# A change to a kernel

A Trainium2 kernel in raw Bass. Each change is traced through the code before it is run; then its result is given, and at the end why.

## The inputs

From the reference program:

~~~python
D_MODEL = 1024
BATCH = 1
SEQ = 256
DEPTH = 4
DEC_BATCH = 8
DEC_SEQ = 16
PAST_LEN = 256
CHUNK = 64
N_MIXERS = 3
N_FOX = (DEPTH + 2) // 3
N_HGRN = (DEPTH + 1) // 3
N_POOL = DEPTH // 3
FOX_HEADS = 16
FOX_HEAD_DIM = D_MODEL // FOX_HEADS
Q_BLOCK = 128
HGRN_HEADS = 8
HGRN_DK = D_MODEL // HGRN_HEADS
HGRN_DV = D_MODEL // HGRN_HEADS
POOL_WINDOWS = (2, 4, 8, 16)
POOL_GROUP = D_MODEL // len(POOL_WINDOWS)
POOL_HIST = max(POOL_WINDOWS) - 1
FFN_HIDDEN = ((8 * D_MODEL + 3 * 256 - 1) // (3 * 256)) * 256
ALPHA = (2 * DEPTH) ** 0.25
BETA = (8 * DEPTH) ** -0.25
LN_EPS = 1e-5
RMS_EPS = 1e-6
kernel_name = 'hybrid_fox_hgrn2_pool_streaming_step'
_drawn_inputs = setup_inputs
def setup_inputs(seed: int = 0) -> dict:
    key = jax.random.key(seed)
    ks = jax.random.split(key, 20)
    nrm = lambda k, shape, s: s * jax.random.normal(k, shape, jnp.float32)
    return {
        'x_prompt': nrm(ks[0], (BATCH, SEQ, D_MODEL), 1.0),
        'x_sample': nrm(ks[1], (DEC_BATCH, DEC_SEQ, D_MODEL), 1.0),
        'cache_fox_k': nrm(ks[2], (N_FOX, DEC_BATCH, PAST_LEN, FOX_HEADS, FOX_HEAD_DIM), 1.0),
        'cache_fox_v': nrm(ks[3], (N_FOX, DEC_BATCH, PAST_LEN, FOX_HEADS, FOX_HEAD_DIM), 1.0),
        'cache_fox_lf': jax.nn.log_sigmoid(3.0 + jax.random.normal(ks[4], (N_FOX, DEC_BATCH, PAST_LEN, FOX_HEADS), jnp.float32)),
        'state_hgrn': nrm(ks[5], (N_HGRN, DEC_BATCH, HGRN_HEADS, HGRN_DK, HGRN_DV), 0.3),
        'cache_pool': nrm(ks[6], (N_POOL, DEC_BATCH, POOL_HIST, D_MODEL), 1.0),
        'w_fox_in': nrm(ks[7], (N_FOX, D_MODEL, 3 * D_MODEL + FOX_HEADS), D_MODEL ** -0.5),
        'b_fox_f': 1.0 + 5.0 * jax.random.uniform(ks[8], (N_FOX, FOX_HEADS), jnp.float32),
        'w_fox_out': nrm(ks[9], (N_FOX, D_MODEL, D_MODEL), BETA * D_MODEL ** -0.5),
        'w_hgrn_in': nrm(ks[10], (N_HGRN, D_MODEL, 4 * D_MODEL), D_MODEL ** -0.5),
        'hgrn_lb': nrm(ks[11], (DEPTH, HGRN_HEADS * HGRN_DK), 1.0),
        'hgrn_norm_g': 1.0 + nrm(ks[12], (N_HGRN, HGRN_DV), 0.1),
        'w_hgrn_out': nrm(ks[13], (N_HGRN, D_MODEL, D_MODEL), BETA * D_MODEL ** -0.5),
        'w_pool': nrm(ks[14], (N_POOL, len(POOL_WINDOWS), POOL_GROUP, POOL_GROUP), BETA * POOL_GROUP ** -0.5),
        'pool_scale': 1.0 + nrm(ks[15], (N_POOL, D_MODEL), 0.1),
        'w_ffn_in': nrm(ks[16], (DEPTH, D_MODEL, 2 * FFN_HIDDEN), D_MODEL ** -0.5),
        'w_ffn_out': nrm(ks[17], (DEPTH, FFN_HIDDEN, D_MODEL), BETA * FFN_HIDDEN ** -0.5),
        'ln_g': 1.0 + nrm(ks[18], (DEPTH, 2, D_MODEL), 0.1),
        'ln_b': nrm(ks[19], (DEPTH, 2, D_MODEL), 0.05),
    }
def setup_inputs(seed=0):
    import zlib
    import numpy as np
    out = dict(_drawn_inputs(seed))
    spreads = {}
    factors = {'cache_fox_lf': 4.432, 'state_hgrn': 4.258, 'hgrn_norm_g': 3.907}
    for name, (base, spread) in spreads.items():
        noise = np.random.default_rng([zlib.crc32(name.encode()), seed]).standard_normal(out[name].shape)
        drawn = base * np.exp(spread * noise) if base else spread * noise
        out[name] = __import__('jax').numpy.asarray(drawn.astype(out[name].dtype))
    for name, factor in factors.items():
        out[name] = (out[name] * factor).astype(out[name].dtype)
    return out
~~~

## The kernel

This version passes the check below. Parts that the changes do not touch are left out, as marked.

~~~python
from contextlib import ExitStack
import concourse.bass as bass
from concourse import mybir
F32 = mybir.dt.float32
F32R = mybir.dt.float32r
I32 = mybir.dt.int32
ALU = mybir.AluOpType
ACT = mybir.ActivationFunctionType
AX_X = mybir.AxisListType.X
D = 1024
P = 128
KD = D // P
SEQ, DB, DT, PAST = 256, 8, 16, 256
NTOK = 3
T = NTOK * P
DEPTH = 4
KINDS = ("fox", "hgrn", "pool")
HEADS, HD = 16, 64
# ... lines 19 to 22 left out
ALPHA = (2 * DEPTH) ** 0.25
SCALE = HD ** -0.5
LN_EPS, RMS_EPS = 1e-5, 1e-6
MASKED = -1e30
NEWTON = 3
RSQRT = 3 + 3 * NEWTON
RSTD = 3
# ... lines 30 to 35 stand in the diff
LCOLS = [T if 2 * m <= DT else SEQ for m in LEVELS]
LOFF = [sum(LCOLS[:n]) for n in range(len(LEVELS))]
LALL = sum(LCOLS)
TILE_LEVELS = (7, 7, 4)
CROWS = 64 + DT
LAID = 17
KV = 3
def phase_starts():
    starts, n = [], 0
    for i in range(DEPTH):
# ... lines 46 to 56 left out
def trunk_program(nc, x_prompt, x_sample, cache_fox_k, cache_fox_v, cache_fox_lf, state_hgrn, cache_pool,
# ... lines 58 to 63 left out
    LN_LAST = 2 * DEPTH - 1
    with ExitStack() as ctx:
        place = {}
        def sb(name, shape, offset, dt=F32):
            size = 4
            for s in shape[1:]:
                size *= s
            size = -(-size // 32) * 32
            place[name] = offset + size
            return nc.alloc_sbuf_tensor_at(name, shape, dt, offset=offset)
        def after(name):
            return place[name]
# ... lines 76 to 78 left out
        w_raw = sb("w_raw", [P, RING, 2 * WCOLS], base)
        w_lo = sb("w_lo", [P, RING, 2 * WCOLS], base, F32R)
        w_hi = sb("w_hi", [P, RING, 2 * WCOLS], after("w_lo"), F32R)
        x_tok = sb("x_tok", [P, NTOK, D], after("w_hi"))
        gb = sb("gb", [P, 2, D], after("x_tok"))
        ident = sb("ident", [P, P], after("gb"))
        causal = sb("causal", [P, P], after("ident"))
        ident_r = sb("ident_r", [P, P], after("causal"), F32R)
        causal_r = sb("causal_r", [P, P], after("ident_r"), F32R)
        fold = sb("fold", [P, 4, DT], after("causal_r"))
        half = sb("half", [P, 2], after("fold"))
        own = sb("own", [P, 2, HD], after("half"))
        lbT = sb("lbT", [P, KD, DEPTH], after("own"))
        lb_col = sb("lb_col", [P, KD], after("lbT"))
# ... lines 93 to 99 stand in the diff
        eps = sb("eps", [P, 1], after("lnv"))
        warm = sb("warm", [P, 1], after("eps"))
        var = sb("var", [P, NTOK], after("warm"))
        nt = sb("nt", [P, NTOK], after("var"))
        xT_hi = sb("xT_hi", [P, KD, T], after("nt"), F32R)
        xT_lo = sb("xT_lo", [P, KD, T], after("xT_hi"), F32R)
        qT = sb("qT", [P, KD, T], after("xT_lo"))
# ... lines 107 to 125 left out
        k_c = sb("k_c", [P, KV, 2, WCOLS], after("rcp"))
        v_c = sb("v_c", [P, KV, 2, WCOLS], after("k_c"))
# ... lines 128 to 180 left out
        ysc = sb("ysc", [P, 2, WCOLS], after("zq"))
        for name, end in place.items():
            assert end <= nc.sbuf_usable_end, (name, end, nc.sbuf_usable_end)
        lb_rows = sb("lb_rows", [DEPTH, D], u0)
        ps = ctx.enter_context(nc.psum_tensor("ps", [P, 8, 512], F32))
        raw_loaded = [sem(f"raw_loaded{n}") for n in range(RING)]
        hi_ready = sem("hi_ready")
        lo_ready = sem("lo_ready")
        unit_used = sem("unit_used")
# ... lines 190 to 198 left out
        gb_loaded = sem("gb_loaded")
        eps_set = sem("eps_set")
        def marks(prefix, turns, counts, skipped=()):
            sems = {k: sem(f"{prefix}_{k}") for k in counts}
            return [{k: (sems[k], sum(c for m in range(n) if (k, m) not in skipped)) for k, c in counts.items()}
                    for n in range(turns)]
# ... lines 205 to 212 stand in the diff
        fox_layers = [i for i in range(DEPTH) if KINDS[i % 3] == "fox"]
        FOX = dict(zip(fox_layers, marks("fox", len(fox_layers), {
            "wf_in": 16, "bf_in": 16, "lfc_in": 16, "wf_hi": 1, "wf_lo": 1, "q_a": 1, "q_d": 1, "k_a": 1, "k_d": 1, "v_a": 1, "v_d": 1, "fproj": 1,
            "z": 1, "zma": 2, "ze": 1, "zl": 1, "lf": 1, "cT": 5, "cT_ev": 5, "kT_done": KD, "kT_a": KD,
            "ones": 1, "c": 1 + DB, "laid": LAID, "c_hi": 2, "c_lo": 2,
            **{k: HEADS for k in ("scores", "nmax", "exp", "rcp", "pT", "pT_ev", "o", "o_ev")},
# ... lines 219 to 224 left out
        HGR = {i: {k: (sem(f"hgrn_{k}"), 0) for k in (
# ... lines 226 to 228 left out
            for i in range(DEPTH) if KINDS[i % 3] == "hgrn"}
        POOL = {i: {k: (sem(f"pool_{k}"), 0) for k in (
            "in", "consts", "hist_T", "hist_ev", "ext", "w", "z", "hi", "lo", "ysc", "stored")}
            for i in range(DEPTH) if KINDS[i % 3] == "pool"}
# ... lines 233 to 235 left out
        S_BANK, PT_BANK, O_BANK, KT_BANKS, SS_BANK, SPT_BANK = (0, 1), 2, 3, 4, 6, 7
# ... lines 237 to 253 left out
        def _(sync):
            def load(m, parts):
                if m >= RING:
                    sync.wait_ge(unit_used, m - RING + 1)
                for kk in range(2):
                    dst, src = parts(kk)
                    sync.dma_start(dst, src).then_inc(raw_loaded[m % RING], 16)
            def square(w, m, u, cols):
                slot = m % RING
                rows = w.rearrange("(u kk p) n -> u kk p n", kk=2, p=P)
                load(m, lambda kk: (w_raw[:, slot, kk * WCOLS:(kk + 1) * WCOLS], rows[u, kk, :, cols:cols + WCOLS]))
            def chunks(w, m0, n):
                for c in range(n):
                    for u in range(CU):
                        square(w, m0 + CU * c + u, u, c * WCOLS)
            sync.dma_start(x_tok[:, 0:2, :], x_prompt.rearrange("b (a p) d -> p (b a) d", p=P)).then_inc(x_loaded, 16)
            sync.dma_start(x_tok[:, 2, :], x_sample.rearrange("b t d -> (b t) d")).then_inc(x_loaded, 16)
            for i in range(DEPTH):
# ... lines 272 to 275 left out
                elif kind == "hgrn":
                    chunks(w_hgrn_in[j], s["mix"], 8)
                    chunks(w_hgrn_out[j], s["out"], 2)
                else:
                    for u in range(2):
                        m = s["out"] + u
                        load(m, lambda kk: (
                            w_raw[:, m % RING, kk * WCOLS:(kk + 1) * WCOLS].rearrange("p (g c) -> p g c", g=2),
                            w_pool[j, 2 * u:2 * u + 2, kk * P:(kk + 1) * P, :].rearrange("g p c -> p g c")))
                up = w_ffn_in[i].rearrange("(u kk p) (a n) -> u kk p a n", kk=2, p=P, a=2)
                for c in range(CF):
                    for u in range(CU):
                        m = s["up"] + CU * c + u
                        load(m, lambda kk: (
                            w_raw[:, m % RING, kk * WCOLS:(kk + 1) * WCOLS].rearrange("p (a n) -> p a n", a=2),
                            up[u, kk, :, :, c * 256:(c + 1) * 256]))
                for h in range(2):
                    for u in range(CF):
                        square(w_ffn_out[i], s["down"] + h * CF + u, u, h * WCOLS)
        @block.scalar
        def _(act):
            def w_hi_of(m):
                if m >= UNITS:
                    return
                slot = m % RING
                act.wait_ge(raw_loaded[slot], 32 * (m // RING + 1))
                if m >= RING:
                    act.wait_ge(unit_used, m - RING + 1)
                nc.scalar.activation(w_hi[:, slot, :], w_raw[:, slot, :], ACT.Copy).then_inc(hi_ready, 1)
            def ahead(m0):
                for u in range(CU):
                    w_hi_of(m0 + RING + u)
            def transposed(done, hi, width=T):
                for k in range(KD):
                    act.wait_ge(*at(done, k + 1))
                    nc.scalar.activation(xT_hi[:, k, 0:width], ps[:, k, 0:width], ACT.Copy).then_inc(hi[0], 1)
            def transposed_tile(n, t):
                for hf in range(2):
                    act.wait_ge(*at(TR[n]["done"], 2 * t + hf + 1))
                    nc.scalar.activation(xT_hi[:, 4 * hf:4 * hf + 4, t * P:(t + 1) * P], turned(n, t, hf)[1],
                                         ACT.Copy).then_inc(TR[n]["hi"][0], 1)
            def rstd_of(n, t):
                ln = LN[n]
                act.wait_ge(*at(ln["aggr"], t + 1))
                nc.scalar.activation(lnv[:, t, 0:1], mv[:, t, 1:2], ACT.Ln, bias=eps[:, 0:1]).then_inc(ln["log"][0], 1)
                act.wait_ge(*at(ln["log"], t + 1))
                nc.scalar.activation(rstd[:, t:t + 1], lnv[:, t, 0:1], ACT.Exp, scale=-0.5).then_inc(ln["exp"][0], 1)
            def normed_x(n):
                for t in range(NTOK):
                    rstd_of(n, t)
                    if n < LN_LAST:
                        transposed_tile(n + 1, t)
            def log_exp_table():
                nc.scalar.preload_act_table_set("natural_log_exp_and_others")
            def ffn(i):
                f, m0 = FFN[i], START[i]["up"]
                for c in range(CF):
                    k, b0 = c % 2, 4 * ((c + 1) % 2)
                    ahead(m0 + CU * c)
                    act.wait_ge(unit_used, m0 + CU * (c + 1))
                    if c >= 2:
                        act.wait_ge(*at(f["h32"], c - 1))
# ... lines 338 to 341 left out
                for u in range(2 * CF - TAIL):
                    w_hi_of(START[i]["down"] + u + RING)
            def last_w_hi(start, units):
                for u in range(2 * units - TAIL, 2 * units):
                    w_hi_of(start + u + RING)
            def fox(i, j):
                f, m0 = FOX[i], START[i]["mix"]
                for u in range(6 * CU):
                    w_hi_of(m0 + u + RING)
                    if u == CU - 1:
                        act.wait_ge(unit_used, m0 + CU)
                        for e in range(2):
                            rows = slice(HD * e, HD * e + HD)
# ... lines 355 to 370 left out
                    if u == 3 * CU - 1:
                        act.wait_ge(unit_used, m0 + 3 * CU)
                        nc.scalar.activation(kv_tok[:, 0, :, 0:WCOLS], ps[:, 0:3, :], ACT.Copy).then_inc(f["k_a"][0], 1)
                    if u == 5 * CU - 1:
                        act.wait_ge(unit_used, m0 + 5 * CU)
                        nc.scalar.activation(kv_tok[:, 1, :, 0:WCOLS], ps[:, 0:3, :], ACT.Copy).then_inc(f["v_a"][0], 1)
                for n in range(HEADS + 2):
# ... lines 378 to 397 left out
                    if n < HEADS:
                        act.wait_ge(*at(f["nmax"], n + 1))
                        for q, lo, hi in ((0, 0, P), (1, P, T)):
                            ins = nc.scalar.activation(p_p[:, n % 2, lo:hi], ps[:, S_BANK[n % 2], lo:hi], ACT.Exp,
                                                       bias=nmx[:, n % 2, q:q + 1], accum_out=rs[:, n % 2, q:q + 1])
                        ins.then_inc(f["exp"][0], 1)
# ... lines 404 to 406 left out
                for u in range(2 * CU - TAIL):
                    w_hi_of(START[i]["out"] + u + RING)
            def hgrn(i, j):
                f, m0 = HGR[i], START[i]["mix"]
                for c in range(8):
# ... lines 412 to 414 left out
                    h4 = slice(4 * (c % 2), 4 * (c % 2) + 4)
                    cols = slice(WCOLS * (c % 2), WCOLS * (c % 2) + WCOLS)
                    if c < 2:
                        nc.scalar.activation(qT[:, h4, :], ps[:, b0:b0 + 4, 0:T], ACT.Silu).then_inc(f["ev"][0], 1)
                    elif c < 4:
# ... lines 420 to 422 left out
                    elif c < 6:
                        nc.scalar.activation(vg[:, 0, :, cols], ps[:, b0:b0 + 3, :], ACT.Copy).then_inc(f["ev"][0], 1)
                    else:
                        nc.scalar.activation(vg[:, 1, :, cols], ps[:, b0:b0 + 3, :], ACT.Silu).then_inc(f["ev"][0], 1)
# ... lines 427 to 453 left out
                for u in range(2 * CU - TAIL):
                    w_hi_of(START[i]["out"] + u + RING)
            def pool(i, j):
                f = POOL[i]
                for t in range(NTOK):
                    rstd_of(2 * i - 1, t)
# ... lines 460 to 465 left out
                    for hf in range(2):
                        ks = slice(4 * hf, 4 * hf + 4)
# ... lines 468 to 479 left out
                for u in range(2):
                    w_hi_of(START[i]["out"] + RING + u)
            for u in range(RING):
# ... lines 483 to 489 left out
            for i in range(DEPTH):
# ... lines 491 to 497 left out
                elif i % 3 == 1:
# ... lines 499 to 501 left out
                if i + 1 == DEPTH or KINDS[(i + 1) % 3] != "pool":
# ... lines 503 to 505 left out
        def _(dve):
            V = nc.vector
            def w_lo_of(m):
                if m >= UNITS:
                    return
                slot = m % RING
                dve.wait_ge(hi_ready, m + 1)
                V.tensor_tensor(w_lo[:, slot, :], w_raw[:, slot, :], w_hi[:, slot, :].bitcast(F32),
                                ALU.subtract).then_inc(lo_ready, 1)
            def ahead(m0):
                for u in range(CU):
                    w_lo_of(m0 + RING + u)
            def split(hi, lo, width=T):
                for k in range(KD):
                    dve.wait_ge(*at(hi, k + 1))
                    V.tensor_tensor(xT_lo[:, k, 0:width], ps[:, k, 0:width], xT_hi[:, k, 0:width].bitcast(F32),
                                    ALU.subtract).then_inc(lo[0], 1)
            def split_tile(n, t):
                for hf in range(2):
                    ks, tt = slice(4 * hf, 4 * hf + 4), slice(t * P, (t + 1) * P)
                    dve.wait_ge(*at(TR[n]["hi"], 2 * t + hf + 1))
                    V.tensor_tensor(xT_lo[:, ks, tt], turned(n, t, hf)[1], xT_hi[:, ks, tt].bitcast(F32),
                                    ALU.subtract).then_inc(TR[n]["lo"][0], 1)
            def rsqrt(v, r, mark, before):
# ... lines 530 to 532 left out
                V.tensor_scalar(r.bitcast(I32), r.bitcast(I32), -1.0, float(0x5F3759DF), ALU.mult,
                                ALU.add).then_inc(mark[0], 1)
                for n in range(NEWTON):
# ... lines 536 to 541 left out
                    V.scalar_tensor_tensor(out=r, in0=nt[:, :], scalar=1.5, in1=r, op0=ALU.add,
                                           op1=ALU.mult).then_inc(mark[0], 1)
            def residual_tile(n, h, t, bank0, scaled=None):
                ln, cols, k = LN[n], slice(h * WCOLS, (h + 1) * WCOLS), NTOK * h + t
                y = ps[:, bank0 + t, :]
                if scaled is not None:
                    if k >= 2:
                        dve.wait_ge(*at(ln["resid"], k - 1))
                    V.tensor_tensor(ysc[:, k % 2, :], y, scale_bc[:, cols], ALU.mult).then_inc(scaled[0], 1)
                    dve.wait_ge(*at(scaled, k + 1))
                    y = ysc[:, k % 2, :]
                V.scalar_tensor_tensor(out=x_tok[:, t, cols], in0=x_tok[:, t, cols], scalar=ALPHA, in1=y,
                                       op0=ALU.mult, op1=ALU.add).then_inc(ln["resid"][0], 1)
                dve.wait_ge(*at(ln["resid"], k + 1))
# ... lines 556 to 565 stand in the diff
                                       op0=ALU.subtract, op1=ALU.mult).then_inc(ln["gx"][0], 1)
                dve.wait_ge(*at(ln["exp"], t + 1))
                V.scalar_tensor_tensor(out=v, in0=r, scalar=-0.5, in1=r, op0=ALU.mult,
                                       op1=ALU.mult).then_inc(ln["rstd"][0], 1)
                dve.wait_ge(*at(ln["rstd"], RSTD * t + 1))
                V.scalar_tensor_tensor(out=v, in0=mv[:, t, 1:2], scalar=LN_EPS, in1=v, op0=ALU.add,
                                       op1=ALU.mult).then_inc(ln["rstd"][0], 1)
                dve.wait_ge(*at(ln["rstd"], RSTD * t + 2))
                V.scalar_tensor_tensor(out=r, in0=v, scalar=1.5, in1=r, op0=ALU.add, op1=ALU.mult).then_inc(ln["rstd"][0], 1)
                dve.wait_ge(*at(ln["rstd"], RSTD * t + 3))
                dve.wait_ge(*at(ln["gx"], t + 1))
                for h in range(2):
                    x, cols = x_tok[:, t, h * WCOLS:(h + 1) * WCOLS], slice(h * WCOLS, (h + 1) * WCOLS)
                    V.scalar_tensor_tensor(out=x, in0=x, scalar=r, in1=gb[:, 1, cols], op0=ALU.mult,
                                           op1=ALU.add).then_inc(ln["x"][0], 1)
            def product_and_norm(n, start, units, bank0):
                early = 2 * units - TAIL
                split_at = min(units - 1, early)
                for u in range(split_at):
                    w_lo_of(start + u + RING)
                dve.wait_ge(unit_used, start + units)
                for t in range(NTOK):
                    residual_tile(n, 0, t, bank0[0])
                for u in range(split_at, early):
                    w_lo_of(start + u + RING)
                turn = n < LN_LAST and not (n % 2 and KINDS[((n + 1) // 2) % 3] == "pool")
# ... lines 592 to 601 stand in the diff
                    split_tile(n + 1, NTOK - 1)
                for u in range(early, 2 * units):
                    w_lo_of(start + u + RING)
            def ffn(i):
                f, m0 = FFN[i], START[i]["up"]
                for c in range(CF):
                    k, b0 = c % 2, 4 * ((c + 1) % 2)
                    ahead(m0 + CU * c)
                    dve.wait_ge(*at(f["silu"], c + 1))
                    if c >= 2:
                        dve.wait_ge(*at(f["hi"], c - 1))
                        dve.wait_ge(*at(f["lo"], c - 1))
                    V.tensor_tensor(h32[:, k], sg[:, k], ps[:, b0 + 2:b0 + 4, 0:T], ALU.mult).then_inc(f["h32"][0], 1)
                    dve.wait_ge(*at(f["hi"], c + 1))
                    V.tensor_tensor(hT_lo[:, 2 * c:2 * c + 2, :], h32[:, k], hT_hi[:, 2 * c:2 * c + 2, :].bitcast(F32),
                                    ALU.subtract).then_inc(f["lo"][0], 1)
            def fox(i, j):
                f, m0 = FOX[i], START[i]["mix"]
                V.memset(ones[:, :], 1.0).then_inc(f["ones"][0], 1)
                for u in range(6 * CU):
                    w_lo_of(m0 + u + RING)
# ... lines 623 to 626 left out
                    if u == 2 * CU - 1:
                        dve.wait_ge(unit_used, m0 + 2 * CU)
                        for e in range(2):
                            rows = slice(HD * e, HD * e + HD)
# ... lines 631 to 636 left out
                        V.tensor_tensor(z[:, :, :], ps[:, 3, 0:NTOK * HEADS].rearrange("p (t h) -> p t h", t=NTOK),
                                        bf[:, :].unsqueeze(1).broadcast_to([P, NTOK, HEADS]), ALU.add).then_inc(f["z"][0], 1)
# ... lines 639 to 657 left out
                    if u == 13:
                        dve.wait_ge(*at(f["cT_ev"], 5))
                        dve.wait_ge(*at(f["ones"], 1))
                        V.tensor_tensor_scan(cp[:, :], ones[:, 0:SEQ], cp[:, :], 0.0, ALU.mult, ALU.add).then_inc(f["c"][0], 1)
                    if 13 <= u < 13 + DB // 2:
                        for b in (2 * (u - 13), 2 * (u - 13) + 1):
                            V.tensor_tensor_scan(craw[:, b, :], ones[:, :], craw[:, b, :], 0.0, ALU.mult,
                                                 ALU.add).then_inc(f["c"][0], 1)
# ... lines 666 to 676 left out
                    if u == 4 * CU - 1:
                        dve.wait_ge(unit_used, m0 + 4 * CU)
                        V.tensor_copy(kv_tok[:, 0, :, WCOLS:D], ps[:, 4:7, :]).then_inc(f["k_d"][0], 1)
                    if u == 6 * CU - 1:
                        dve.wait_ge(unit_used, m0 + 6 * CU)
                        V.tensor_copy(kv_tok[:, 1, :, WCOLS:D], ps[:, 4:7, :]).then_inc(f["v_d"][0], 1)
                dve.wait_ge(*at(f["kstored"], 16 * 2))
                for n in range(HEADS + 2):
# ... lines 685 to 690 left out
                    if n >= 2:
                        m = n - 2
                        ks, tt = slice(4 * (m % 2), 4 * (m % 2) + 4), slice(SEQ + DT * (m // 2), SEQ + DT * (m // 2) + DT)
                        dve.wait_ge(*at(f["s_hi"], m + 1))
                        V.tensor_tensor(xT_lo[:, ks, tt], ps[:, FOLD_BANK[m], T:T + 4 * DT].rearrange("p (g q) -> p g q", g=4),
                                        xT_hi[:, ks, tt].bitcast(F32), ALU.subtract).then_inc(f["s_lo"][0], 1)
# ... lines 697 to 705 left out
                    if 1 <= n <= HEADS:
                        m = n - 1
                        dve.wait_ge(*at(f["exp"], m + 1))
# ... lines 709 to 726 left out
            def hgrn(i, j):
# ... lines 728 to 738 left out
                def distances(h, s):
# ... lines 740 to 742 left out
                    V.tensor_tensor_scan(b_h[:, :], cut[:, :], b_h[:, :], 0.0, ALU.mult, ALU.add).then_inc(f["b"][0], 1)
# ... lines 744 to 750 left out
                    for lo, hi, m in ((0, SEQ, P), (SEQ, T, DT)):
                        blk = b_h[:, lo:hi].rearrange("p (a m) -> p a m", m=m)
                        ins = V.tensor_tensor(e_l[:, lo:hi].rearrange("p (a m) -> p a m", m=m),
                                              blk[:, :, m - 1:m].broadcast_to([P, (hi - lo) // m, m]), blk, ALU.subtract)
# ... lines 755 to 777 left out
                def mask(h, t):
# ... lines 779 to 782 left out
                    for a, (lo, hi) in enumerate(nn):
                        ins = V.tensor_tensor(sc2[:, lo:hi, :] if t == 2 else sc[:, t, lo:hi, :],
                                              ps[:, bank + a, 0:(hi - lo) * P].rearrange("p (l s) -> p l s", s=P),
                                              lmask[:, lo:hi, :], ALU.mult)
                    ins.then_inc(f["scm"][0], 1)
                def prompt_state(h, s, turn):
# ... lines 789 to 793 left out
                    V.scalar_tensor_tensor(out=s_fin[:, s, :], in0=s1[:, :], scalar=e_b[:, s, SEQ - 1:SEQ],
                                           in1=ps[:, 4, 0:P], op0=ALU.mult, op1=ALU.add).then_inc(f["sfin_ev"][0], 1)
                def results(h):
                    dve.wait_ge(*at(f["ss"], NTOK * h + NTOK))
                    V.tensor_scalar(var[:, :], ss[:, :], 1.0 / P, RMS_EPS, ALU.mult, ALU.add).then_inc(f["rr"][0], 1)
# ... lines 799 to 807 left out
                def sample_states(h, s):
                    dve.wait_ge(*at(f["upd"], h + 1))
                    for b in range(DB):
                        ins = V.scalar_tensor_tensor(
                            out=S_b[:, s, b, :], in0=S_b[:, s, b, :],
                            scalar=e_b[:, s, SEQ + DT * b + DT - 1:SEQ + DT * b + DT],
                            in1=ps[:, 6 + b // 4, (b % 4) * P:(b % 4 + 1) * P], op0=ALU.mult, op1=ALU.add)
# ... lines 815 to 833 left out
            def pool(i, j):
# ... lines 835 to 842 left out
                def low_part(g):
                    dve.wait_ge(*at(f["hi"], g + 1))
                    V.tensor_tensor(xT_lo[:, 2 * g:2 * g + 2, :], zp[:, 2 * g:2 * g + 2, :],
                                    xT_hi[:, 2 * g:2 * g + 2, :].bitcast(F32), ALU.subtract).then_inc(f["lo"][0], 1)
                chained(V.reciprocal(cnt[:, :], cnt[:, :]))
                for g in range(4):
                    k2s = slice(2 * g, 2 * g + 2)
# ... lines 850 to 852 left out
                    for e in range(g + 1):
                        d, lo = 1 << e, (1 << (e + 1)) - 1
                        dve.wait_ge(*at(f["w"], step))
                        po, so = wp[e % 2], ws[e % 2]
                        chained(V.tensor_tensor(po[:, :, lo:], pp[:, :, lo:], pp[:, :, lo - d:HIST + SEQ - d], ALU.add))
# ... lines 858 to 875 left out
                    V.tensor_copy(mv[:, 0, :], mv[:, 0, :]).then_inc(f["z"][0], 1)
# ... lines 877 to 884 left out
            V.tensor_copy(lbT[:, :, :], ps[:, 6, 0:KD * DEPTH].rearrange("p (k r) -> p k r", k=KD)).then_inc(lbT_ready, 1)
# ... lines 886 to 891 left out
            V.tensor_reduce(lb_sum[:, :], lbT[:, :, :], AX_X, ALU.add).then_inc(lb_steps, 1)
            dve.wait_ge(lb_steps, 4)
            V.reciprocal(lb_sum[:, :], lb_sum[:, :]).then_inc(lb_steps, 1)
            dve.wait_ge(lb_steps, 5)
            V.tensor_tensor(lb_col[:, :], lbT[:, :, 1], lb_sum[:, :], ALU.mult).then_inc(lb_steps, 1)
            dve.wait_ge(lb_steps, 6)
            V.tensor_scalar(oml_col[:, :], lb_col[:, :], -1.0, 1.0, ALU.mult, ALU.add).then_inc(lb_steps, 1)
            for t in range(NTOK):
                split_tile(0, t)
            for i in range(DEPTH):
# ... lines 902 to 904 left out
                if kind == "pool":
# ... lines 906 to 908 left out
                    for h in range(2):
                        dve.wait_ge(unit_used, s["out"] + h + 1)
                        for t in range(NTOK):
                            residual_tile(2 * i, h, t, 4 - 4 * h, POOL[i]["ysc"])
                            if h == 1:
                                normalise_tile(2 * i, t)
                    for t in range(NTOK):
                        split_tile(2 * i + 1, t)
                    for u in range(2):
                        w_lo_of(s["out"] + RING + u)
# ... lines 919 to 923 left out
        def _(pool):
# ... lines 925 to 930 left out
            def residual(n):
                pool.wait_ge(*at(LN[n]["x"], 2 * NTOK))
                if n < LN_LAST:
                    load_gb(n + 1)
            def fox(i, j):
# ... lines 936 to 941 left out
                def load_k(n):
                    b, hf = n // 2, n % 2
                    pool.dma_start(k_c[:, n % KV, :, :], cache_fox_k[j, b].rearrange("(a p) h d -> p a (h d)", p=P)[
                        :, :, hf * WCOLS:(hf + 1) * WCOLS]).then_inc(f[f"k{n % KV}"][0], 16)
                def load_v(n):
                    b, hf = n // 2, n % 2
                    pool.dma_start(v_c[:, n % KV, :, :], cache_fox_v[j, b].rearrange("(a p) h d -> p a (h d)", p=P)[
                        :, :, hf * WCOLS:(hf + 1) * WCOLS]).then_inc(f[f"v{n % KV}"][0], 16)
# ... lines 950 to 973 left out
                for e in range(2):
                    rows = slice(HD - HD * e, P - HD * e)
# ... lines 976 to 993 left out
                def load_new(n):
                    b, hf = n // 2, n % 2
                    pool.dma_start(v_new[0:DT, n % 2, :], kv_tok[DT * b:DT * b + DT, 1, 2, hf * WCOLS:(hf + 1) * WCOLS]).then_inc(
# ... lines 997 to 1081 left out
            def pooling(i, j):
                f = POOL[i]
                pool.dma_start(pool_prompt[j, 0], x_tok[P - HIST:P, 1, :]).then_inc(f["stored"][0], 16)
                for b in range(DB):
                    pool.dma_start(pool_sample[j, b], x_tok[DT * b + 1:DT * b + DT, 2, :]).then_inc(f["stored"][0], 16)
# ... lines 1087 to 1091 left out
            G.memset(half[:, :], 1.0).then_inc(const_set, 1)
# ... lines 1093 to 1097 left out
            G.affine_select(out=half[:, 0:1], in_=half[:, 0:1], compare_op=ALU.is_ge, fill=0.0, base=HD - 1,
                            pattern=[[0, 1]], channel_multiplier=-1).then_inc(ident_ready, 1)
            G.affine_select(out=half[:, 1:2], in_=half[:, 1:2], compare_op=ALU.is_ge, fill=0.0, base=-HD,
# ... lines 1101 to 1112 left out
            for g in range(4):
                rows = slice(32 * g, 32 * g + 32)
                pool.wait_ge(const_r, 2 + g)
                G.tensor_tensor(fold[rows, g, :], ident[rows, 32 * g:32 * g + DT], ident[rows, 32 * g + DT:32 * g + 2 * DT],
                                ALU.add).then_inc(const_r, 1)
            load_gb(0)
            pool.wait_ge(rowsT_done, 1)
            for i in range(DEPTH):
                {"fox": fox, "hgrn": hgrn, "pool": pooling}[KINDS[i % 3]](i, i // 3)
                residual(2 * i)
                if i + 1 < DEPTH and KINDS[(i + 1) % 3] == "pool":
                    pooling_inputs(i + 1, (i + 1) // 3)
                if i + 1 < DEPTH:
                    residual(2 * i + 1)
            for t in range(2):
                pool.wait_ge(*at(LN[LN_LAST]["x"], 2 * t + 2))
                pool.dma_start(y_prompt[0, t * P:(t + 1) * P, :], x_tok[:, t, :]).then_inc(y_stored, 16)
            pool.wait_ge(*at(LN[LN_LAST]["x"], 2 * NTOK))
            pool.dma_start(y_sample.rearrange("b t d -> (b t) d"), x_tok[:, 2, :]).then_inc(y_stored, 16)
# ... lines 1132 to 1140 left out
        def _(pe):
            mm = nc.tensor.matmul
            def unit_fm(m, u, bank0, x_hi, x_lo, wait_x=None):
                slot = m % RING
                pe.wait_ge(lo_ready, m + 1)
                for kk in range(2):
                    k = 2 * u + kk
                    if wait_x is not None:
                        wait_x(k)
                    for n in range(4):
                        cols = slice(kk * WCOLS + n * P, kk * WCOLS + (n + 1) * P)
                        out = ps[:, bank0 + n, 0:T]
                        mm(out, w_hi[:, slot, cols], x_hi[:, k, :], start=k == 0, stop=False)
# ... lines 1154 to 1162 stand in the diff
            def unit_tm(m, u, bank0, x_hi, x_lo, nk):
                pe.wait_ge(lo_ready, m + 1)
                for kk in range(2):
                    for t in range(NTOK):
                        last = tm(m, u, kk, t, bank0, x_hi, x_lo, nk)
                last.then_inc(unit_used, 1)
            def turn_tile(n, t, ready):
                for hf in range(2):
                    bank, out = turned(n, t, hf)
                    ready(t, hf)
                    for k in range(4):
                        c = (4 * hf + k) * P
                        ins = nc.tensor.transpose(out[:, k, :], x_tok[:, t, c:c + P], ident[:, :])
                    ins.then_inc(TR[n]["done"][0], 1)
# ... lines 1177 to 1183 stand in the diff
                        for kk in range(2):
# ... lines 1185 to 1194 stand in the diff
                return lambda k: pe.wait_ge(*at(TR[n]["lo"], 5 + k // 4))
            def ffn(i):
                f, s = FFN[i], START[i]
                for c in range(CF):
                    if c >= 2:
                        pe.wait_ge(*at(f["h32"], c - 1))
                    for u in range(CU):
                        unit_fm(s["up"] + CU * c + u, u, 4 * ((c + 1) % 2), xT_hi, xT_lo, x_ready(2 * i + 1) if c == 0 else None)
                pe.wait_ge(*at(f["h32"], CF - 1))
                for u in range(CF):
                    pe.wait_ge(*at(f["lo"], u + 1))
                    unit_tm(s["down"] + u, u, 0, hT_hi, hT_lo, KF)
                pe.wait_ge(*at(f["h32"], CF))
                for u in range(CF - TAIL):
                    unit_tm(s["down"] + CF + u, u, 4, hT_hi, hT_lo, KF)
                tail_tm(2 * i + 1, s["down"] + 2 * CF - TAIL, CF - TAIL, 4, hT_hi, hT_lo, KF)
            def out_product(i, first=0):
                for u in range(first, CU):
                    unit_tm(START[i]["out"] + u, u, 4, xT_hi, xT_lo, KD)
                for u in range(CU - TAIL):
                    unit_tm(START[i]["out"] + CU + u, u, 0, xT_hi, xT_lo, KD)
                tail_tm(2 * i, START[i]["out"] + 2 * CU - TAIL, CU - TAIL, 0, xT_hi, xT_lo, KD)
            def fox(i, j):
                f, m0 = FOX[i], START[i]["mix"]
                def forget_logits():
                    pe.wait_ge(*at(f["wf_lo"], 1))
                    pe.wait_ge(*at(f["q_a"], 1))
                    for t in range(NTOK):
                        out, tt = ps[:, 3, t * HEADS:(t + 1) * HEADS], slice(t * P, (t + 1) * P)
                        for k in range(KD):
                            mm(out, xT_hi[:, k, tt], wf_hi[:, k, :], start=k == 0, stop=False)
                            mm(out, xT_hi[:, k, tt], wf_lo[:, k, :], start=False, stop=False)
                            last = mm(out, xT_lo[:, k, tt], wf_hi[:, k, :], start=False, stop=k == KD - 1)
                    last.then_inc(f["fproj"][0], 1)
# ... lines 1229 to 1278 left out
                def p_scores(h):
                    bank = S_BANK[h % 2]
                    if h >= 2:
                        pe.wait_ge(*at(f["exp"], h - 1))
                    for lo, hi, off, q in ((0, P, 0, 0), (0, SEQ, P, 1)):
# ... lines 1284 to 1288 left out
                        last = mm(ps[:, bank, off + hi - P:off + hi], ident_r[:, :], causal_r[:, :], start=False, stop=True,
                                  skip_group_check=True)
                    last.then_inc(f["scores"][0], 1)
# ... lines 1292 to 1302 left out
                def p_turn(h):
                    pe.wait_ge(*at(f["exp"], h + 1))
# ... lines 1305 to 1330 left out
                def p_out(h):
# ... lines 1332 to 1336 left out
                    pT, cols = pT_p[:, h % 2, :], slice(HD * h, HD * h + HD)
                    mm(ps[:, O_BANK, 0:HD], pT[:, 0:P], kv_tok[:, 1, 0, cols], start=True, stop=True)
                    mm(ps[:, O_BANK, HD:2 * HD], pT[:, P:2 * P], kv_tok[:, 1, 0, cols], start=True, stop=False)
                    mm(ps[:, O_BANK, HD:2 * HD], pT[:, 2 * P:T], kv_tok[:, 1, 1, cols], start=False, stop=True).then_inc(
                        f["o"][0], 1)
                def s_pairs(n):
# ... lines 1343 to 1348 left out
                    now = slice(SEQ + DT * (n // 2), SEQ + DT * (n // 2) + DT)
                    for g in range(4):
                        rows, k = slice(32 * g, 32 * g + 32), 4 * (n % 2) + g
                        mm(ps[rows, SS_BANK, 0:PAST], qs[:, k, n // 2, :, :].rearrange("p e q -> p (e q)"), ktc[:, g, :], start=True, stop=False,
                           skip_group_check=True)
                    for g in range(4):
                        rows, k = slice(32 * g, 32 * g + 32), 4 * (n % 2) + g
# ... lines 1356 to 1359 left out
                def s_out(n):
# ... lines 1361 to 1363 left out
                    for a in range(3):
                        for g in range(4):
                            cols = slice(g * P, (g + 1) * P)
                            v = v_c[:, n % KV, a, cols] if a < 2 else v_new[:, n % 2, cols]
                            last = mm(ps[32 * g:32 * g + 32, SPT_BANK, T:T + P], pT_s[:, n % 2, a * P + 32 * g:a * P + 32 * g + 32], v,
                                      start=a == 0, stop=a == 2, skip_group_check=True)
                    last.then_inc(f["s_o"][0], 1)
# ... lines 1371 to 1396 left out
            def hgrn(i, j):
# ... lines 1398 to 1409 left out
                def head(h, s):
# ... lines 1411 to 1419 left out
                    def pairs(t):
                        tt, bank = slice(t * P, (t + 1) * P), 2 * (t % 2)
                        mm(ps[:, bank, 0:P].unsqueeze(1), k_h[:, s, tt], qT[:, ds(h, 1), tt], start=True, stop=True)
                        for n in range(TILE_LEVELS[t]):
                            side = lev[:, s, LOFF[n] + t * P:LOFF[n] + (t + 1) * P]
                            last = mm(ps[:, bank + (n + 1) // 4, ((n + 1) % 4) * P:((n + 1) % 4 + 1) * P], side, side,
                                      start=True, stop=True)
                        last.then_inc(f["sc"][0], 1)
# ... lines 1428 to 1468 left out
            def pool(i, j):
                f, m0 = POOL[i], START[i]["out"]
                pe.wait_ge(*at(f["ext"], 2 * NTOK))
                for h in range(2):
                    m = m0 + h
                    pe.wait_ge(lo_ready, m + 1)
                    for gg in range(2):
                        g = 2 * h + gg
                        pe.wait_ge(*at(f["lo"], g + 1))
                        for t in range(NTOK):
                            out, tt = ps[:, 4 - 4 * h + t, gg * 256:(gg + 1) * 256], slice(t * P, (t + 1) * P)
                            for kk in range(2):
                                cols = slice(kk * WCOLS + gg * 256, kk * WCOLS + (gg + 1) * 256)
# ... lines 1482 to 1484 left out
                                last = mm(out, xT_lo[:, k, tt], w_hi[:, m % RING, cols], start=False, stop=kk == 1)
                    last.then_inc(unit_used, 1)
# ... lines 1487 to 1492 left out
            for t in range(NTOK):
                turn_tile(0, t, lambda t, hf: pe.wait_ge(x_loaded, 32))
# ... lines 1495 to 1532 left out
~~~

## The check

Each version is built for the chip and then run in the instruction-level simulator with its race detector on. The run must end, and the outputs must be finite and agree with the reference within bounds. A version can fail by a data race, a semaphore race, a deadlock, NaN or inf, wrong values, a read of memory that it has not written, or a refusal by the build. The simulator fills memory that was never written with NaN and refuses most reads of bytes that still belong to an earlier tile. The race detector takes semaphore waits and drains, with what follows from them, as order. Queue order serves between TensorE's matmuls and transposes, except in the row-tile case below; on another engine it does not order a compute instruction's write after an earlier compute instruction's read, whatever the distance. It also counts as data races, when nothing orders them, two engines on one PSUM bank and 32-partition quadrant, reads included; two matmuls from different row tiles of one tiling mode into one bank and quadrant; and two Pool instructions in which different Q7 cores both read or both write the same 16 partitions, the cores being counted from each operand's start partition. A wait on an engine's compute instruction covers its earlier compute instructions. Most reads of SBUF or PSUM bytes last written under another tensor's name are refused, padding included.

## Change 1, to the kernel above

~~~diff
--- before.py
+++ after.py
@@ -30,6 +30,7 @@
 RING = 6
 TAIL = 4
 WCOLS = 512
+HCOLS = WCOLS // 2
 CU = D // (2 * P)
 CF = KF // 2
 LEVELS = (1, 2, 4, 8, 16, 32, 64)
@@ -93,7 +94,7 @@
         oml_col = sb("oml_col", [P, KD], after("lb_col"))
         lb_max = sb("lb_max", [P, KD], after("oml_col"))
         lb_sum = sb("lb_sum", [P, KD], after("lb_max"))
-        stats = sb("stats", [P, NTOK, 2, 6], after("lb_sum"))
+        stats = sb("stats", [P, NTOK, 3, 6], after("lb_sum"))
         mv = sb("mv", [P, NTOK, 2], after("stats"))
         rstd = sb("rstd", [P, NTOK], after("mv"))
         lnv = sb("lnv", [P, NTOK, 2], after("rstd"))
@@ -205,8 +206,8 @@
         def at(mark, value):
             return mark[0], value + mark[1]
         pooled = [2 * i for i in range(DEPTH) if KINDS[i % 3] == "pool"]
-        LN = marks("ln", 2 * DEPTH, {"tile": NTOK - 1, "resid": 2 * NTOK, "stat": NTOK, "aggr": NTOK, "log": NTOK, "exp": NTOK,
-                                     "gx": NTOK, "rstd": NTOK * RSTD, "x": 2 * NTOK}, [("tile", n) for n in pooled])
+        LN = marks("ln", 2 * DEPTH, {"tile": NTOK - 1, "half": 1, "resid": 2 * NTOK + 1, "stat": NTOK, "aggr": NTOK, "log": NTOK, "exp": NTOK,
+                                     "gx": NTOK, "rstd": NTOK * RSTD, "x": 2 * NTOK}, [(k, n) for k in ("tile", "half") for n in pooled])
         TR = marks("tr", 2 * DEPTH, {"done": 2 * NTOK, "hi": 2 * NTOK, "lo": 2 * NTOK},
                    [(k, n) for k in ("hi", "lo") for n in pooled])
         FFN = marks("ffn", DEPTH, {k: CF for k in ("silu", "h32", "hi", "lo")})
@@ -556,10 +557,20 @@
                 ins = V.bn_stats(stats[:, t, h, :], x_tok[:, t, cols])
                 if h == 1:
                     ins.then_inc(ln["stat"][0], 1)
-            def normalise_tile(n, t):
+            def residual_part(n, part, bank0):
+                ln, t = LN[n], NTOK - 1
+                cols = slice(WCOLS + part * HCOLS, WCOLS + (part + 1) * HCOLS)
+                V.scalar_tensor_tensor(out=x_tok[:, t, cols], in0=x_tok[:, t, cols], scalar=ALPHA,
+                                       in1=ps[:, bank0 + t, part * HCOLS:(part + 1) * HCOLS],
+                                       op0=ALU.mult, op1=ALU.add).then_inc(ln["resid"][0], 1)
+                dve.wait_ge(*at(ln["resid"], 2 * NTOK + part))
+                ins = V.bn_stats(stats[:, t, 1 + part, :], x_tok[:, t, cols])
+                if part == 1:
+                    ins.then_inc(ln["stat"][0], 1)
+            def normalise_tile(n, t, parts=2):
                 ln, r, v = LN[n], rstd[:, t:t + 1], lnv[:, t, 1:2]
                 dve.wait_ge(*at(ln["stat"], t + 1))
-                V.bn_aggr(mv[:, t, :], stats[:, t, :, :].rearrange("p a b -> p (a b)")).then_inc(ln["aggr"][0], 1)
+                V.bn_aggr(mv[:, t, :], stats[:, t, 0:parts, :].rearrange("p a b -> p (a b)")).then_inc(ln["aggr"][0], 1)
                 dve.wait_ge(*at(ln["aggr"], t + 1))
                 dve.wait_ge(gb_loaded, 32 * (n + 1))
                 V.scalar_tensor_tensor(out=x_tok[:, t, :], in0=x_tok[:, t, :], scalar=mv[:, t, 0:1], in1=gb[:, 0, :],
@@ -592,10 +603,13 @@
                 for t in range(NTOK):
                     if t < NTOK - 1:
                         dve.wait_ge(*at(LN[n]["tile"], t + 1))
+                        residual_tile(n, 1, t, bank0[1])
                     else:
+                        dve.wait_ge(*at(LN[n]["half"], 1))
+                        residual_part(n, 0, bank0[1])
                         dve.wait_ge(unit_used, start + 2 * units)
-                    residual_tile(n, 1, t, bank0[1])
-                    normalise_tile(n, t)
+                        residual_part(n, 1, bank0[1])
+                    normalise_tile(n, t, 3 if t == NTOK - 1 else 2)
                     if turn and t:
                         split_tile(n + 1, t - 1)
                 if turn:
@@ -1154,9 +1168,9 @@
                         mm(out, w_hi[:, slot, cols], x_lo[:, k, :], start=False, stop=False)
                         last = mm(out, w_lo[:, slot, cols], x_hi[:, k, :], start=False, stop=k == KD - 1)
                 last.then_inc(unit_used, 1)
-            def tm(m, u, kk, t, bank0, x_hi, x_lo, nk):
-                slot, k, cols = m % RING, 2 * u + kk, slice(kk * WCOLS, (kk + 1) * WCOLS)
-                out, tt = ps[:, bank0 + t, :], slice(t * P, (t + 1) * P)
+            def tm(m, u, kk, t, bank0, x_hi, x_lo, nk, lo=0, width=WCOLS):
+                slot, k, cols = m % RING, 2 * u + kk, slice(kk * WCOLS + lo, kk * WCOLS + lo + width)
+                out, tt = ps[:, bank0 + t, lo:lo + width], slice(t * P, (t + 1) * P)
                 mm(out, x_hi[:, k, tt], w_hi[:, slot, cols], start=k == 0, stop=False)
                 mm(out, x_hi[:, k, tt], w_lo[:, slot, cols], start=False, stop=False)
                 return mm(out, x_lo[:, k, tt], w_hi[:, slot, cols], start=False, stop=k == nk - 1)
@@ -1177,7 +1191,7 @@
             def normed(n):
                 return lambda t, hf: pe.wait_ge(*at(LN[n]["x"], 2 * t + hf + 1))
             def tail_tm(n, m, u, bank0, x_hi, x_lo, nk):
-                for t in range(NTOK):
+                for t in range(NTOK - 1):
                     for v in range(TAIL):
                         if t == 0:
                             pe.wait_ge(lo_ready, m + v + 1)
@@ -1185,10 +1199,18 @@
                             if t and n < LN_LAST and v == TAIL - 1 and kk == 1:
                                 turn_tile(n + 1, t - 1, normed(n))
                             last = tm(m + v, u + v, kk, t, bank0, x_hi, x_lo, nk)
-                        if t == NTOK - 1:
+                    last.then_inc(LN[n]["tile"][0], 1)
+                t = NTOK - 1
+                for part in range(2):
+                    for v in range(TAIL):
+                        for kk in range(2):
+                            if n < LN_LAST and part == 1 and v == TAIL - 1 and kk == 0:
+                                turn_tile(n + 1, t - 1, normed(n))
+                            last = tm(m + v, u + v, kk, t, bank0, x_hi, x_lo, nk, part * HCOLS, HCOLS)
+                        if part == 1:
                             last.then_inc(unit_used, 1)
-                        elif v == TAIL - 1:
-                            last.then_inc(LN[n]["tile"][0], 1)
+                    if part == 0:
+                        last.then_inc(LN[n]["half"][0], 1)
                 if n < LN_LAST:
                     turn_tile(n + 1, NTOK - 1, normed(n))
             def x_ready(n):
~~~

### Trace

1. The hunks, in order.
- `HCOLS = WCOLS // 2`: 256, a new constant.
- `stats` goes from `[P, NTOK, 2, 6]` to `[P, NTOK, 3, 6]`. Per partition that is 144 to 216 bytes, padded 160 to 224; every later buffer moves by 64 bytes.
- `LN`: new semaphore `half` (1 per norm), `resid` count 6 to 7, skip list now covers `tile` and `half` for `pooled`.
- New `residual_part`; `normalise_tile` gains `parts`, slicing `stats`.
- `product_and_norm`: tile 2 waits on `half`, does part 0, waits on `unit_used`, then does part 1.
- `tm` gains `lo` and `width`, which narrow the weight columns and the PSUM output.
- `tail_tm`: tiles 0 and 1 as before; tile 2 runs in two column halves, with `half` after part 0 and four `unit_used` increments in part 1. `turn_tile(n + 1, 1)` moves to part 1, v=3, kk=0.

2. Sizes. D=1024 gives CU=4. FFN_HIDDEN=2816 gives KF=22 and CF=11. For the out product `tail_tm` gets u = CU - TAIL = 0 and bank0 = 0; for the ffn it gets u = 7 and bank0 = 4. Tile 2 therefore lies in bank 2 (out) or bank 6 (down), output `ps[:, bank0 + 2, lo:lo + width]`: part 0 in columns 0 to 255, part 1 in 256 to 511, on all 128 partitions.

3. `stats` layout. `stats[:, t, 0:parts, :].rearrange("p a b -> p (a b)")` is contiguous for parts 2 (12 values) and 3 (18 values). For tile 2, row 0 is written by `residual_tile(n, 0, 2)`, and rows 1 and 2 by `residual_part`. For tiles 0 and 1, row 2 is never read. In the pool path, `normalise_tile(2 * i, t)` takes the default 2 and `residual_tile` writes rows 0 and 1, so no unwritten row is read. Whether `bn_aggr` weights groups of 512, 256 and 256 by count, the Trainium skill does not say; this stays open and concerns values only.

4. Accumulation flags. Does `start=k == 0` in part 1 damage part 0? In the out product u=0, so part 1 at v=0, kk=0 has start=True in the same bank. The Trainium skill's PSUM page says the flag clears the written bits of the bank and quadrants, not data. Part 0 has finished accumulating at that point, and its data stays. In the ffn, k=0 was handled at full width in `unit_tm`, so on the chip both halves add on. On the chip the values hold.

5. Who orders tile 2's two halves between TensorE and VectorE? On TensorE, after part 0 (v=0..3, kk=0..1, 24 matmuls) comes `last.then_inc(LN[n]["half"][0], 1)`, and the next instructions are part 1, v=0, kk=0: `mm(out, x_hi..., w_hi...)` into `ps[:, 2, 256:512]`. No wait stands between them; `lo_ready` is waited for only at `t == 0` of the earlier loop.

On VectorE, `dve.wait_ge(*at(LN[n]["half"], 1))` is followed by `residual_part(n, 0, bank0[1])`, whose `in1=ps[:, bank0 + t, 0:256]` is a read of bank 2 on all four quadrants. That read is after part 0 and before VectorE's wait on `unit_used`.

So at n=0, once `half` reaches 1, TensorE is free to issue part 1's v=0, 1, 2 (18 matmuls) into bank 2 while VectorE reads bank 2. Disjoint columns do not help: the PSUM page says that engines must be kept apart by bank and 32-partition quadrant, and that a collision happens on disjoint columns as well.

6. Does any wait in part 1 close this? The only one is inside `turn_tile(n + 1, 1, normed(n))` at v=3, kk=0. It waits for `LN["x"]` at 3 and 4, which `normalise_tile(n, 1)` increments before VectorE waits for `half`. It says nothing of the part 0 read, and it comes after 18 matmuls. In the other direction, VectorE's read does not wait for part 1 either. The pair is unordered on every schedule. In the old code tile 2's read waited for `unit_used` at start + 2 * units, after TensorE's last write to that bank. Tiles 0 and 1 have banks of their own, so their early reads are clean. The same pair recurs in bank 6 at n=1.

7. Weight ring. Are slots freed too early? Part 0 uses all four units m to m+3 without incrementing `unit_used`; part 1 increments once per v after that unit's last use. The total stays 4. RING=6 holds the four. This closes on `if part == 1: last.then_inc(unit_used, 1)`.

8. `resid` counts. For an ordinary norm: h=0 gives 1 to 3, h=1 tiles 0 and 1 give 4 and 5, part 0 gives 6, part 1 gives 7. The waits `2 * NTOK + part` are 6 and 7, which agree. For the pooled norm n=4 (i=2), the printed loop calls `residual_tile` for h in 0, 1 and t in 0..2: six increments. `marks` counts 7 for it, since the skip list has only `tile` and `half`.

Base for n=5 is then 5 * 7 = 35, while real increments at that point are 4 * 7 + 6 = 34. In `residual_tile(5, 0, 0)` the increment makes 35 and the next wait is for `k + 1` above 35, that is 36. VectorE is itself the one that would increment next, so it stops for ever. That is a second certain fault, but at layer 2's ffn. Lines 906 to 908 are not shown; the six printed increments matched the old count of 6.

9. Other places. `half` for n=5 has base 4 after n=0..3, with n=4 skipped, and n=4 does not increment it: consistent. `tile` likewise. Tile 1's turn waits on `x` values that VectorE produces before `half`, so no cycle arises there. The bank chosen by `turned` is not shown. The narrower `tm` operands are 256 columns, within a bank. The 64-byte growth is small.

10. Weighing. Two faults are certain. The bank 2 conflict at n=0, between part 1's matmuls and VectorE's part 0 read, arises in layer 0's out product. The `resid` miscount hangs VectorE only at n=5. The race is met first, so the forecast is a data race in PSUM.

Verdict before the run: it fails with a data race (chance of passing: 2 in 100).

### Result

The version failed with a data race.

~~~text
PsumBankConflict: PSUM bank conflict (core 0): DVE READ(ps) and the earlier PE WRITE(ps) both use PSUM bank 2, partitions 0-31, and nothing orders them: the earlier instruction is PE instruction #1534 and engine DVE is only synchronized with PE instructions through #1516.
Prior Instruction I-9333 :  PE Matmult out=[dt.float32@ps_set+1280:[[4096, 128], [1, 256]]] in=[dt.float32r@w_hi_51_set+768:[[6144, 128], [1, 256]], dt.float32r@xT_lo_75_set+2176:[[3072, 128], [1, 128]]] start_tensor_calc=False stop_tensor_calc=False tile_size=(128, 128) tile_position=(0, 0)  update:S[unit_used]++1
Current Instruction I-4000 : DVE TensorScalarPtr wait:S[ln_half]>=1 out=[dt.float32@x_tok_52_set+2560:[[3072, 128], [1, 256]]] in=[dt.float32@x_tok_52_set+2560:[[3072, 128], [1, 256]], 1.681792830507429, dt.float32@ps_set+1024:[[4096, 128], [1, 256]]] op0=AluOpType.mult reverse0=False op1=AluOpType.add reverse1=False apply_transpose=False is_tensor_scalar_addr=False is_scalar_tensor_tensor=True is_tensor_tensor_scan=False negate_second_output=False  update:S[ln_resid]++1
~~~

## Why change 1 failed

Another version passed the same check. Against the failing version (the hunks that bear on the fault; 3 others are left out):

~~~diff
--- before.py
+++ after.py
@@ -206,8 +205,8 @@
         def at(mark, value):
             return mark[0], value + mark[1]
         pooled = [2 * i for i in range(DEPTH) if KINDS[i % 3] == "pool"]
-        LN = marks("ln", 2 * DEPTH, {"tile": NTOK - 1, "half": 1, "resid": 2 * NTOK + 1, "stat": NTOK, "aggr": NTOK, "log": NTOK, "exp": NTOK,
-                                     "gx": NTOK, "rstd": NTOK * RSTD, "x": 2 * NTOK}, [(k, n) for k in ("tile", "half") for n in pooled])
+        LN = marks("ln", 2 * DEPTH, {"tile": NTOK - 1, "resid": 2 * NTOK, "stat": NTOK, "aggr": NTOK, "log": NTOK, "exp": NTOK,
+                                     "gx": NTOK, "rstd": NTOK * RSTD, "x": 2 * NTOK}, [("tile", n) for n in pooled])
         TR = marks("tr", 2 * DEPTH, {"done": 2 * NTOK, "hi": 2 * NTOK, "lo": 2 * NTOK},
                    [(k, n) for k in ("hi", "lo") for n in pooled])
         FFN = marks("ffn", DEPTH, {k: CF for k in ("silu", "h32", "hi", "lo")})
@@ -557,20 +559,10 @@
                 ins = V.bn_stats(stats[:, t, h, :], x_tok[:, t, cols])
                 if h == 1:
                     ins.then_inc(ln["stat"][0], 1)
-            def residual_part(n, part, bank0):
-                ln, t = LN[n], NTOK - 1
-                cols = slice(WCOLS + part * HCOLS, WCOLS + (part + 1) * HCOLS)
-                V.scalar_tensor_tensor(out=x_tok[:, t, cols], in0=x_tok[:, t, cols], scalar=ALPHA,
-                                       in1=ps[:, bank0 + t, part * HCOLS:(part + 1) * HCOLS],
-                                       op0=ALU.mult, op1=ALU.add).then_inc(ln["resid"][0], 1)
-                dve.wait_ge(*at(ln["resid"], 2 * NTOK + part))
-                ins = V.bn_stats(stats[:, t, 1 + part, :], x_tok[:, t, cols])
-                if part == 1:
-                    ins.then_inc(ln["stat"][0], 1)
-            def normalise_tile(n, t, parts=2):
+            def normalise_tile(n, t):
                 ln, r, v = LN[n], rstd[:, t:t + 1], lnv[:, t, 1:2]
                 dve.wait_ge(*at(ln["stat"], t + 1))
-                V.bn_aggr(mv[:, t, :], stats[:, t, 0:parts, :].rearrange("p a b -> p (a b)")).then_inc(ln["aggr"][0], 1)
+                V.bn_aggr(mv[:, t, :], stats[:, t, :, :].rearrange("p a b -> p (a b)")).then_inc(ln["aggr"][0], 1)
                 dve.wait_ge(*at(ln["aggr"], t + 1))
                 dve.wait_ge(gb_loaded, 32 * (n + 1))
                 V.scalar_tensor_tensor(out=x_tok[:, t, :], in0=x_tok[:, t, :], scalar=mv[:, t, 0:1], in1=gb[:, 0, :],
@@ -603,13 +595,10 @@
                 for t in range(NTOK):
                     if t < NTOK - 1:
                         dve.wait_ge(*at(LN[n]["tile"], t + 1))
-                        residual_tile(n, 1, t, bank0[1])
                     else:
-                        dve.wait_ge(*at(LN[n]["half"], 1))
-                        residual_part(n, 0, bank0[1])
                         dve.wait_ge(unit_used, start + 2 * units)
-                        residual_part(n, 1, bank0[1])
-                    normalise_tile(n, t, 3 if t == NTOK - 1 else 2)
+                    residual_tile(n, 1, t, bank0[1])
+                    normalise_tile(n, t)
                     if turn and t:
                         split_tile(n + 1, t - 1)
                 if turn:
@@ -1168,9 +1157,9 @@
                         mm(out, w_hi[:, slot, cols], x_lo[:, k, :], start=False, stop=False)
                         last = mm(out, w_lo[:, slot, cols], x_hi[:, k, :], start=False, stop=k == KD - 1)
                 last.then_inc(unit_used, 1)
-            def tm(m, u, kk, t, bank0, x_hi, x_lo, nk, lo=0, width=WCOLS):
-                slot, k, cols = m % RING, 2 * u + kk, slice(kk * WCOLS + lo, kk * WCOLS + lo + width)
-                out, tt = ps[:, bank0 + t, lo:lo + width], slice(t * P, (t + 1) * P)
+            def tm(m, u, kk, t, bank0, x_hi, x_lo, nk):
+                slot, k, cols = m % RING, 2 * u + kk, slice(kk * WCOLS, (kk + 1) * WCOLS)
+                out, tt = ps[:, bank0 + t, :], slice(t * P, (t + 1) * P)
                 mm(out, x_hi[:, k, tt], w_hi[:, slot, cols], start=k == 0, stop=False)
                 mm(out, x_hi[:, k, tt], w_lo[:, slot, cols], start=False, stop=False)
                 return mm(out, x_lo[:, k, tt], w_hi[:, slot, cols], start=False, stop=k == nk - 1)
@@ -1191,28 +1180,21 @@
             def normed(n):
                 return lambda t, hf: pe.wait_ge(*at(LN[n]["x"], 2 * t + hf + 1))
             def tail_tm(n, m, u, bank0, x_hi, x_lo, nk):
-                for t in range(NTOK - 1):
+                for t in range(NTOK):
                     for v in range(TAIL):
                         if t == 0:
                             pe.wait_ge(lo_ready, m + v + 1)
                         for kk in range(2):
-                            if t and n < LN_LAST and v == TAIL - 1 and kk == 1:
-                                turn_tile(n + 1, t - 1, normed(n))
+                            if t == NTOK - 1 and n < LN_LAST and v == TAIL // 2 and kk == 0:
+                                turn_tile(n + 1, 0, normed(n))
                             last = tm(m + v, u + v, kk, t, bank0, x_hi, x_lo, nk)
-                    last.then_inc(LN[n]["tile"][0], 1)
-                t = NTOK - 1
-                for part in range(2):
-                    for v in range(TAIL):
-                        for kk in range(2):
-                            if n < LN_LAST and part == 1 and v == TAIL - 1 and kk == 0:
-                                turn_tile(n + 1, t - 1, normed(n))
-                            last = tm(m + v, u + v, kk, t, bank0, x_hi, x_lo, nk, part * HCOLS, HCOLS)
-                        if part == 1:
+                        if t == NTOK - 1:
                             last.then_inc(unit_used, 1)
-                    if part == 0:
-                        last.then_inc(LN[n]["half"][0], 1)
+                        elif v == TAIL - 1:
+                            last.then_inc(LN[n]["tile"][0], 1)
                 if n < LN_LAST:
-                    turn_tile(n + 1, NTOK - 1, normed(n))
+                    for t in range(1, NTOK):
+                        turn_tile(n + 1, t, normed(n))
             def x_ready(n):
                 return lambda k: pe.wait_ge(*at(TR[n]["lo"], 5 + k // 4))
             def ffn(i):
~~~

The rule is in the PSUM skill page and the message applies it: two engines may not use one bank and 32-partition quadrant at once, disjoint columns included.

In `tail_tm`, tile 2 of `LN` 0 lies in bank 2. After part 0, `last.then_inc(LN[n]["half"][0], 1)` releases VectorE, whose `residual_part(n, 0, bank0[1])` reads columns 0 to 255 (`ps_set+1024`). TensorE goes on without any wait to part 1, columns 256 to 511.

The named write is `ps_set+1280`, that is 1024 + 256. `xT_lo_75_set+2176` is 5 × 384 + 256, so k = 5, v = 2, kk = 1. From #1516, the last VectorE is ordered behind, to #1534 is 18 matmuls: three units, two kk, three matmuls each. The next instructions belong to `turn_tile`.

The repair restores full-width `tm`, drops `residual_part` and `half`, and puts `dve.wait_ge(unit_used, start + 2 * units)` before `residual_tile(n, 1, t, bank0[1])`. All of tile 2's matmuls into the bank then precede the read, which is a cure. The first kernel was protected by that same wait.

A chip would be harmed if the accesses overlap: the page reports `PSUM_COLLISION`, status 1004 and wrong data for the reader.

The trace in hindsight. The forecast was right. Step 5 decided it, and its 18 matmuls equal the message's 1534 − 1516. 

Step 8's second fault holds by the printed lines, not run: six printed `resid` increments against a count of 7 at `LN` 4 leave 34 where 35 is the base, so `residual_tile(5, 0, 0)` reaches 35 and waits for 36. The passing version has `"resid": 2 * NTOK` and lacks that fault. The count rests on lines 906 to 908 being without another increment.

Step 3's doubt about `bn_aggr` with groups of 512, 256 and 256 is not settled by the result. Step 2's KF = 22 and step 9's `turned` rest on left-out lines.

To carry over. When a tile's matmul is split by columns so that another engine can read the first half early, check whether both halves share a PSUM bank and quadrant; a semaphore after the first half does not keep the second half's writes away from the read.
